# A change to a kernel

A Trainium2 kernel in raw Bass. Each change is traced through the code before it is run; then its result is given, and at the end why.

## The inputs

From the reference program:

~~~python
D_MODEL = 1024
BATCH = 1
SEQ = 512
DEPTH = 1
EPS = 1e-6
ROPE_THETA = 500000.0
ROT_FRAC = 4
GLA_HEADS = 4
GLA_DK = 64
GLA_DV = 128
GLA_GATE_RANK = 16
GLA_TAU = 16.0
GLA_CHUNK = 64
DSA_HEADS = 8
DSA_HD = 64
IDX_HEADS = 8
IDX_DIM = 64
DSA_TOPK_MAX = 256
Q_BLOCK = 128
N_GROUPS = 4
EXPERTS_PER_GROUP = 8
N_EXPERTS = N_GROUPS * EXPERTS_PER_GROUP
EXPERT_TOPK = 2
D_EXPERT = D_MODEL // 4
N_BRANCHES = 2
N_MOD = 6
GLA_QK = GLA_HEADS * GLA_DK
GLA_V = GLA_HEADS * GLA_DV
DSA_W = DSA_HEADS * DSA_HD
IDX_Q = IDX_HEADS * IDX_DIM
SPLIT_SIZES = (GLA_QK, GLA_QK, GLA_V, GLA_V, GLA_GATE_RANK,
               DSA_W, DSA_W, DSA_W, IDX_Q, IDX_DIM, IDX_HEADS,
               N_BRANCHES * D_MODEL)
D_IN = sum(SPLIT_SIZES)
kernel_name = "hybrid_gla_dsa_hmoe_block"
_drawn_inputs = setup_inputs
def setup_inputs(seed: int = 0) -> dict:
    key = jax.random.key(seed)
    ks = jax.random.split(key, 32)
    D = D_MODEL
    def nrm(k, shape, scale):
        return jax.random.normal(k, shape, jnp.float32) * scale
    def gain(k, n):
        return 1.0 + 0.02 * jax.random.normal(k, (DEPTH, n), jnp.float32)
    return {
        "x": nrm(ks[0], (BATCH, SEQ, D), 1.0),
        "c": nrm(ks[1], (BATCH, D), 1.0),
        "positions": jnp.broadcast_to(jnp.arange(SEQ, dtype=jnp.int32), (BATCH, SEQ)),
        "w_ada": nrm(ks[2], (DEPTH, D, N_MOD * D), 0.2 * D ** -0.5),
        "b_ada": nrm(ks[3], (DEPTH, N_MOD * D), 0.02),
        "g_pre_mix": gain(ks[4], D),
        "g_post_mix": gain(ks[5], D),
        "g_pre_ffn": gain(ks[6], D),
        "g_post_ffn": gain(ks[7], D),
        "w_in": nrm(ks[8], (DEPTH, D, D_IN), D ** -0.5),
        "w_gla_a2": nrm(ks[9], (DEPTH, GLA_GATE_RANK, GLA_QK), GLA_GATE_RANK ** -0.5),
        "b_gla_a": nrm(ks[10], (DEPTH, GLA_QK), 0.1),
        "g_gla_out": gain(ks[11], GLA_DV),
        "g_idx_k": gain(ks[12], IDX_DIM),
        "w_proj_gla": nrm(ks[13], (DEPTH, GLA_V, D), GLA_V ** -0.5),
        "w_proj_dsa": nrm(ks[14], (DEPTH, DSA_W, D), DSA_W ** -0.5),
        "w_out": nrm(ks[15], (DEPTH, D, D), D ** -0.5),
        "w_router_g": nrm(ks[16], (DEPTH, D, N_GROUPS), D ** -0.5),
        "b_router_g": nrm(ks[17], (DEPTH, N_GROUPS), 0.01),
        "w_router_e": nrm(ks[18], (DEPTH, D, N_EXPERTS), D ** -0.5),
        "b_router_e": nrm(ks[19], (DEPTH, N_EXPERTS), 0.01),
        "w_e_gate": nrm(ks[20], (DEPTH, N_EXPERTS, D, D_EXPERT), D ** -0.5),
        "w_e_up": nrm(ks[21], (DEPTH, N_EXPERTS, D, D_EXPERT), D ** -0.5),
        "w_e_down": nrm(ks[22], (DEPTH, N_EXPERTS, D_EXPERT, D), D_EXPERT ** -0.5),
    }
def setup_inputs(seed=0):
    import zlib
    import numpy as np
    out = dict(_drawn_inputs(seed))
    spreads = {}
    factors = {'g_pre_mix': 4.93,
     'g_post_mix': 8.0,
     'g_pre_ffn': 2.994,
     'g_post_ffn': 8.0,
     'b_gla_a': 5.221,
     'g_gla_out': 7.908,
     'g_idx_k': 6.909,
     'b_router_g': 5.991,
     'b_router_e': 5.545}
    for name, (base, spread) in spreads.items():
        noise = np.random.default_rng([zlib.crc32(name.encode()), seed]).standard_normal(out[name].shape)
        drawn = base * np.exp(spread * noise) if base else spread * noise
        out[name] = __import__('jax').numpy.asarray(drawn.astype(out[name].dtype))
    for name, factor in factors.items():
        out[name] = (out[name] * factor).astype(out[name].dtype)
    return out
~~~

## The kernel

This version passes the check below. Parts that the changes do not touch are left out, as marked.

~~~python
from contextlib import ExitStack
import numpy as np
import concourse.bass as bass
from concourse import mybir
ALU = mybir.AluOpType
ACT = mybir.ActivationFunctionType
F32 = mybir.dt.float32
F32R = mybir.dt.float32r
BF16 = mybir.dt.bfloat16
I32 = mybir.dt.int32
U32 = mybir.dt.uint32
AX = mybir.AxisListType
P = 128
D = 1024
SEQ = 512
TT = SEQ // P
# ... lines 17 to 20 left out
HEADS, HD = 8, 64
TOPK = min(256, SEQ // 4)
ROT = HD // 4
HALF = ROT // 2
THETA = 500000.0
GROUPS, PER_GROUP = 4, 8
NE = GROUPS * PER_GROUP
# ... lines 28 to 39 left out
NPAIR = NE // 2
OWN_DOWN = NPAIR - 3
NOV = 16
NOVP = NOV // 2
NPALL = NPAIR + NOVP
NONE = 2048.0
NU = TT * PAIRS
MOE_G = ("G", "S0")
# ... lines 48 to 53 stand in the diff
WELEM = 3 * D * DE // P
class Bank:
    def __init__(self, full, free):
        self.full, self.free, self.at = full, free, {}
# ... lines 58 to 61 left out
def layer(nc, x, c, positions, w_ada, b_ada, g_pre_mix, g_post_mix, g_pre_ffn, g_post_ffn, w_in,
# ... lines 63 to 65 left out
    y_dram = nc.dram_tensor("y_dram", (2 * SEQ, D), F32, kind="Internal").ap()
# ... lines 67 to 77 left out
    with ExitStack() as ctx:
        place = {}
        def sb(name, shape, dt=F32):
            place[name] = (nc.sbuf_base + 31) // 32 * 32
            return ctx.enter_context(nc.sbuf_tensor(name, shape, dt))
        def rounded(name, n):
            return nc.alloc_sbuf_tensor_at(name + "_r", [P, n], F32R, offset=place[name])
        def sem(name):
            return ctx.enter_context(nc.semaphore(name))
        arena = sb("arena", [P, 4 * WELEM])
        yc = arena[:, 4 * 4096:6 * 4096].rearrange("p (t w n) -> p t w n", t=TT, w=2)
        qs_mem = sb("qs_mem", [P, 4096])
# ... lines 90 to 108 left out
        sig_mem = sb("sig_mem", [P, 4096])
# ... lines 110 to 114 left out
        yb = sig_mem[:, 0:2048].rearrange("p (b n) -> p b n", b=2)
# ... lines 116 to 119 left out
        last_hot = sig_mem[:, 3584:4096].rearrange("p (t n) -> p t n", t=TT)
# ... lines 121 to 125 left out
        gla_mem = sb("gla_mem", [P, 3072])
# ... lines 127 to 136 left out
        w_rt = sb("w_rt", [P, KD, GROUPS + NE])
        ident = sb("ident", [P, P])
        ones = sb("ones", [P, P])
        ones_b = sb("ones_b", [P, P], BF16)
# ... lines 141 to 152 left out
        c32 = sb("c32", [P, KD, 32])
# ... lines 154 to 161 left out
        rtmp_mem = sb("rtmp_mem", [P, HEADS * ROT])
        rtmp = rtmp_mem[:, :].rearrange("p (h r) -> p h r", h=HEADS)
        st = sb("st", [P, 64])
        wi = sb("wi", [P, TT, 8])
# ... lines 166 to 178 left out
        rt = rtmp_mem[:, 0:64].rearrange("p (a t) -> p a t", t=TT)
        el = sb("el", [P, NE])
        pen = sb("pen", [P, NE])
        e12 = sb("e12", [P, 2, TT, NE])
        em = sb("em", [P, TT, NE], BF16)
# ... lines 184 to 225 left out
        down_sets = [[area[2][:, 0:2048], area[2][:, 2048:4096]], [mk_mem[:, :], qs_mem[:, 0:2048]], [qs_mem[:, 2048:4096], gla_mem[:, 0:2048]]]
        lo_hot = [gla_r[:, 2304 + 256 * t:2560 + 256 * t].rearrange("p (w n) -> p w n", w=2) for t in range(TT - 1)]
# ... lines 228 to 240 stand in the diff
        shift_n, scale_n = modT[:, 1, 8:16], st[:, 48:56]
        sgn = nsin[:, :, :].rearrange("p t h -> p (t h)")
        iota_lo2 = rope[:, :, :, :].rearrange("p a t h -> p (a t h)")
        tables = sb("tables", [P, 2, NPALL], U32)
        src_i, dst_i = tables[:, 0, :], tables[:, 1, :]
        idx_c = sb("idx_c", [P, 2], U32)
        spos = sb("spos", [P, 2, TT])
        iota_hi = sb("iota_hi", [P, NOVP + 1])
        iota_lo = sb("iota_lo", [P, P])
# ... lines 250 to 254 left out
        ps, bank = {}, {}
        for n in names:
            ps[n] = ctx.enter_context(nc.psum_tensor("ps" + n, [P, 512], F32))
# ... lines 258 to 291 left out
        ge_in, ge_out, em_ready, pos_ready = (sem(n) for n in ("ge_in", "ge_out", "em_ready", "pos_ready"))
# ... lines 293 to 296 left out
        xg_in = [sem("xg_in0"), sem("xg_in1")]
        idx_set, silu_ready, act_ready, actT_ready, yb_ready = (
# ... lines 299 to 306 stand in the diff
        fsq_in, ex_sub = sem("fsq_in"), sem("ex_sub")
        hot_ready = sem("hot_ready")
        dve_choice, pool_choice = sem("dve_choice"), sem("pool_choice")
        signed, lo2 = {2: 1, 3: 3}, 2
        taken, hot2, columns = {2: 1, 3: 4}, 2, {2: 3, 3: 5}
# ... lines 312 to 317 stand in the diff
        items += [("in", O_IQ), ("in", O_DK), ("in", O_DQ), ("in", O_DV), ("in", O_GQ), ("in", O_GG), ("in", O_GV)]
        items += [("in", O_BG), ("in", O_BG + D), ("proj", 0), ("in", O_BG + 512), ("in", O_BG + D + 512), ("proj", 1)]
# ... lines 320 to 329 left out
        def filled(eng, turn, name=None):
            name = name or where[turn]
            eng.wait_ge(bank[name].full, bank[name].at[turn] + 1)
            return ps[name], bank[name].free
        @block.tensor
        def _(pe):
            def take(name, turn):
                n = bank[name].turn(turn)
                if n:
                    pe.wait_ge(bank[name].free, n)
                return ps[name]
# ... lines 341 to 691 left out
            def all_ranks():
                s = take("S1", "all_ranks")
                for tt in range(TT):
# ... lines 695 to 701 stand in the diff
                if tt < 2:
# ... lines 703 to 712 left out
                if tt == TT - 1:
                    last.then_inc(bank["S1"].full, 1)
            def more_slots():
# ... lines 716 to 722 stand in the diff
                if tt == 2:
                    pe.wait_ge(pool_choice, hot2)
                else:
                    pe.wait_ge(hot_ready, min(tt, 2) + 1)
# ... lines 727 to 757 left out
            base = {n: len(b.at) - (n in ("T0", "T1")) for n, b in bank.items()}
            moe_base.update(base)
            def turn_rows(j, b, loads):
                pe.wait_ge(xg_in[b], 16 * (loads + 1))
                for half in range(2):
                    name = f"T{half}"
                    pe.wait_ge(bank[name].free, base[name] + j)
# ... lines 765 to 768 left out
            def ffn_gate_rows():
                pe.wait_ge(spread_rows, 2)
                for n in range(2):
                    pe.wait_ge(bank[f"A{n}"].free, gf_turn[n])
                    nc.tensor.matmul(ps[f"A{n}"][:, :], ones[:, :], diag_e[:, n * 512:(n + 1) * 512], start=True, stop=True).then_inc(bank[f"A{n}"].full, 1)
            def gate_up_product(j, b, z, loads, g, g_turn, half_pair=None):
                pe.wait_ge(bank[g].free, base[g] + g_turn)
                pe.wait_ge(we_in[z], 16 * 4 * (loads + 1))
                for k in range(KD):
# ... lines 778 to 780 left out
                    for q, w in enumerate(gu_sets[z]):
                        gu = w.rearrange("p (g k f) -> p g k f", g=2, k=KD)[:, :, k, :]
# ... lines 783 to 794 stand in the diff
                for q in range(2):
                    last = nc.tensor.transpose(ps["O"][:, q * P:(q + 1) * P], aact[:, b, q * P:(q + 1) * P], ident[:, :])
                last.then_inc(bank["O"].full, 1)
            def down_product(j, b, z, loads):
                pe.wait_ge(actT_ready, j + 1)
                pe.wait_ge(wd_in[z], 16 * 2 * (loads + 1))
                for n in range(2):
                    name = f"A{n}"
                    pe.wait_ge(bank[name].free, base[name] + j)
# ... lines 804 to 808 left out
            for j in range(NPAIR):
# ... lines 810 to 814 left out
                if j == NPAIR - 1:
                    pe.wait_ge(slot_ready, 2)
                    n_ov = pe.value_load(ovi[0:1, NOV:NOV + 1], min_val=0, max_val=NOV // 2)
# ... lines 818 to 821 left out
                if j == 0:
# ... lines 823 to 832 stand in the diff
                    turn_rows(NPAIR + v, 0, NPAIR // 2 - 1 + v)
# ... lines 834 to 857 stand in the diff
                sp.dma_start(x_in[:, tt, :], x_v[:, tt, :]).then_inc(ld_x[tt], 16)
            vecs = (g_pre_mix, g_pre_ffn, g_post_mix, g_post_ffn)
            for n, v in enumerate(vecs):
# ... lines 861 to 865 left out
            def load(n):
# ... lines 867 to 869 left out
                dst, s = slot_of(it), ring_in[n % 4]
                if it[0] == "ada":
                    grp, q = it[1:]
                    sp.dma_start(dst.rearrange("p (k n) -> p k n", k=2), ada_v[:, 2 * q:2 * q + 2, grp * 2048:(grp + 1) * 2048]).then_inc(s, 16)
                elif it[0] == "in":
                    sp.dma_start(dst.rearrange("p (k n) -> p k n", k=KD), win_v[:, :, it[1]:it[1] + 512]).then_inc(s, 16)
                elif it[0] == "proj":
                    w = dst.rearrange("p (b k n) -> p b k n", b=2, k=4)
                    for b, src in enumerate((pg_v, pd_v)):
                        sp.dma_start(w[:, b, :, :], src[:, :, it[1] * 512:(it[1] + 1) * 512]).then_inc(s, 16)
                else:
                    sp.dma_start(dst.rearrange("p (k n) -> p k n", k=KD), wo_v[:, :, it[1] * 512:(it[1] + 1) * 512]).then_inc(s, 16)
# ... lines 882 to 884 left out
            for q in range(4):
                sp.dma_start(iq_slot[:, 2 * q:2 * q + 2, :], win_v[:, 2 * q:2 * q + 2, O_IQ:O_IQ + 512]).then_inc(yc_in[q], 16)
# ... lines 887 to 911 left out
            def first_gate_up(q):
                for n, src in enumerate((w_e_gate, w_e_up)):
                    dst = gu_sets[0][q][:, 2048 * n:2048 * (n + 1)].rearrange("p (k f) -> p k f", k=KD)
# ... lines 915 to 937 left out
            def third_gate_up(n):
                for q in range(2):
                    src = (weg_v, weu_v)[n]
                    sp.dma_start(gu_sets[2][q][:, 2048 * n:2048 * (n + 1)], src[4 + q]).then_inc(we_in[2], 16)
# ... lines 942 to 958 left out
            for j in range(NPAIR - 2, NPAIR):
                z = j % 3
                sp.wait_ge(bank[MOE_G[(j - 3) % 2]].full, moe_base[MOE_G[(j - 3) % 2]] + (j - 3) // 2 + 1)
                for half in range(2):
                    part = slice(1024 * half, 1024 * (half + 1))
                    for q in range(2):
                        for n, src in enumerate((weg_v, weu_v)):
                            sp.dma_start(gu_sets[z][q][:, 2048 * n:2048 * (n + 1)][:, part], src[2 * j + q][:, part]).then_inc(we_last[j - (NPAIR - 2)] if half else we_in[z], 16)
                pair_down(j)
            y_v = y_dram.rearrange("(w t p) n -> t p w n", w=2, p=P)
            sp.wait_ge(slot_ready, 2)
            n_ov = sp.value_load(ovi[0:1, NOV:NOV + 1], min_val=0, max_val=NOV // 2)
            with sp.If(n_ov > 0):
                with sp.Fori(0, n_ov) as v:
                    e_a = sp.value_load(ovi[0:1, bass.ds(2 * v, 1)], min_val=0, max_val=NE - 1)
# ... lines 974 to 981 stand in the diff
                sp.wait_ge(fin_ready, tt + 1)
                sp.dma_start(out_v[:, tt, :], x1(tt)).then_inc(out_done, 16)
            for half in range(2):
                part = slice(512 * half, 512 * (half + 1))
                sp.wait_ge(fin_ready, TT + half)
                sp.dma_start(out_v[:, TT - 1, part], x1(TT - 1)[:, part]).then_inc(out_done, 16)
            sp.wait_ge(out_done, 16 * (TT + 1))
        @block.gpsimd
        def _(pool):
            def step(ins):
                pstep_n[0] += 1
                ins.then_inc(pstep, 1)
                pool.wait_ge(pstep, pstep_n[0])
# ... lines 995 to 1094 left out
            def index(table, which, j, count):
                pool.tensor_copy(idx_c[:, which:which + 1], table[:, bass.ds(j, 1)]).then_inc(idx_set, 1)
                pool.wait_ge(idx_set, count)
                pool.sem_inc(pstep, 1)
# ... lines 1099 to 1111 stand in the diff
                    gather(src_i[:, j:j + 1], j % 2)
                if j == 1:
                    pool.tensor_tensor(diag_e.rearrange("p (k n) -> p k n", k=KD), ident[:, :].unsqueeze(1).broadcast_to([P, KD, P]),
# ... lines 1115 to 1137 stand in the diff
            for tt in range(TT):
                act.wait_ge(ld_x[tt], 16)
# ... lines 1140 to 1147 left out
            nc.scalar.activation(rope[:, 2, :, :], rope[:, 0, :, :], ACT.Sin, scale=0.5).then_inc(sin_out, 1)
            for k in range(0, KD, 2):
                t, free = filled(act, ("x", k))
                nc.scalar.copy(hT[:, k, :], t[:, :]).then_inc(free, 1)
                act.wait_ge(free, bank[where[("x", k)]].at[("x", k)] + 1)
                act.sem_inc(hraw, 1)
            def mod_row(grp):
# ... lines 1155 to 1159 left out
                nc.scalar.copy(mrow[:, :], a[:, :]).then_inc(mrow_ready, 1)
# ... lines 1161 to 1165 left out
            def split_hi(key, q=None):
                src, _, hi = splits[key]
                part = slice(None) if q is None else slice(1024 * q, 1024 * (q + 1))
                nc.scalar.copy(hi[:, part], src[:, part]).then_inc(hi_ready, 4 if q is None else 1)
# ... lines 1170 to 1387 left out
            def store_rows(tt):
# ... lines 1389 to 1391 left out
                nc.scalar.activation(xn2[:, tt % 2, :].rearrange("p (k q) -> p q k", k=KD), x1(tt).rearrange("p (q k) -> p q k", k=KD), ACT.Copy,
                                     scale=st[:, 60 + tt:61 + tt]).then_inc(xn2_ready, 1)
# ... lines 1394 to 1433 left out
            x1_root(3)
# ... lines 1435 to 1441 stand in the diff
                    g, free = filled(act, ("gf", n), f"A{n}")
                    nc.scalar.copy(gfb[:, n * 512:(n + 1) * 512], g[:, :]).then_inc(free, 1)
            def rows_taken(j, b, scale=scale2, shift=shift2):
                act.wait_ge(bank["T1"].full, moe_base["T1"] + j + 1)
# ... lines 1446 to 1449 left out
            def gate_silu(j, b, g, g_turn):
                act.wait_ge(bank[g].full, moe_base[g] + g_turn + 1)
                nc.scalar.activation(gact[:, b, :], ps[g][:, 0:DE], ACT.Silu).then_inc(silu_ready, 1)
            def act_taken(j, b):
                act.wait_ge(bank["O"].full, moe_base["O"] + j + 1)
# ... lines 1455 to 1465 stand in the diff
            act.wait_ge(ge_in, 1)
            nc.scalar.activation(gp[:, :, 0:GROUPS], gp[:, :, 0:GROUPS], ACT.Exp)
            nc.scalar.activation(rt[:, 4, :], rt[:, 3, :], ACT.Exp).then_inc(ge_out, 1)
            for j in range(NPAIR):
                if j:
                    rows_taken(j, j % 2)
# ... lines 1472 to 1480 stand in the diff
                if j == 1:
                    gate_copy()
                if 0 < j <= OWN_DOWN:
# ... lines 1484 to 1500 stand in the diff
                    n = tt + 20 * half
                    nc.scalar.activation(scratch2[:, 512 * half:512 * (half + 1)], ps[name][:, :], ACT.Square, accum_out=st[:, n:n + 1]).then_inc(fms_ready, 1)
            def rooted(tt):
                act.wait_ge(fsq_in, tt + 1)
                nc.scalar.activation(st[:, 8 + tt:9 + tt], st[:, 4 + tt:5 + tt], ACT.Sqrt).then_inc(fsq_ready, 1)
# ... lines 1506 to 1513 stand in the diff
            dn = [0]
            def step(ins):
                dn[0] += 1
                ins.then_inc(dstep, 1)
                dve.wait_ge(dstep, dn[0])
# ... lines 1519 to 1535 left out
            for bits in (2 ** 8, 2 ** 18, None):
                part = round(rest * bits) / bits if bits else rest
# ... lines 1538 to 1943 left out
            scale_x1(3)
# ... lines 1945 to 1952 stand in the diff
            dve.sem_inc(free, 1)
            step(V.tensor_tensor(gp[:, :, 0:GROUPS], gp[:, :, 0:GROUPS], top[:, :, 0:1].broadcast_to([P, TT, GROUPS]), ALU.subtract))
            step(V.tensor_tensor(rt[:, 3, :], etop[:, :, 1], etop[:, :, 0], ALU.subtract))
            dve.sem_inc(ge_in, 1)
            x_e, cum, base_d = (cnt[:, n, :] for n in range(3))
            def more_positions():
# ... lines 1959 to 1964 stand in the diff
                step(V.tensor_tensor(x_m, n_e.unsqueeze(2).broadcast_to([P, NE, SEQ // SLOT]), thr[:, :].unsqueeze(1).broadcast_to([P, NE, SEQ // SLOT]), ALU.is_gt))
                step(V.tensor_reduce(x_e, x_m, AX.X, ALU.add))
                step(V.tensor_tensor_scan(cum, ones[:, 0:NE], x_e, 0.0, ALU.mult, ALU.add))
# ... lines 1968 to 1975 left out
                pos = spos[:, :, :].rearrange("p w t -> p (w t)")
                names = rowid[:, :, :, :].rearrange("p w t a -> p (w t) a")
                nn = 2 * TT
                step(V.tensor_tensor(hi_ge[:, :, :], pos.unsqueeze(2).broadcast_to([P, nn, NOVP + 1]), iota_hi[:, :].unsqueeze(1).broadcast_to([P, nn, NOVP + 1]), ALU.is_ge))
# ... lines 1980 to 1985 stand in the diff
                step(V.tensor_tensor(ovc[:, :, :], iotaf[:, 0:NOV].unsqueeze(2).broadcast_to([P, NOV, NE]), cum.unsqueeze(1).broadcast_to([P, NOV, NE]), ALU.is_ge))
                step(V.tensor_reduce(ovf[:, 0:NOV], ovc[:, :, :], AX.X, ALU.add))
                step(V.tensor_scalar(ovf[:, 0:NOV], ovf[:, 0:NOV], float(NE - 1), None, ALU.min))
                step(V.tensor_scalar(cnt[:, 5, 0:NOV // 2], iotaf[:, 0:NOV // 2], 2.0, None, ALU.mult))
                step(V.tensor_tensor(cnt[:, 6, 0:NOV // 2], cnt[:, 5, 0:NOV // 2], cum[:, NE - 1:NE].broadcast_to([P, NOV // 2]), ALU.is_lt))
                step(V.tensor_reduce(ovf[:, NOV:NOV + 1], cnt[:, 6, 0:NOV // 2], AX.X, ALU.add))
# ... lines 1992 to 1997 stand in the diff
                dve.sem_inc(slot_ready, 1)
            def choice_weights():
                dve.wait_ge(ge_out, 1)
                step(V.tensor_reduce(rt[:, 7, :], gp[:, :, 0:GROUPS], AX.X, ALU.add))
                step(V.tensor_scalar(rt[:, 8, :], rt[:, 4, :], 1.0, None, ALU.add))
# ... lines 2003 to 2018 stand in the diff
                for q in range(4):
                    shifted(h2g[:, b, q, :], ps["T0"][:, q * P:(q + 1) * P], q, h2g_ready[0], scale, shift)
                dve.wait_ge(h2g_ready[0], 4 * j + 4)
                dve.sem_inc(bank["T0"].free, 1)
            def gated(j, b, g, g_turn):
                dve.wait_ge(silu_ready, j + 1)
                dve.wait_ge(bank[g].full, moe_base[g] + g_turn + 1)
                V.tensor_tensor(aact[:, b, :].rearrange("p (k q) -> p q k", k=2), gact[:, b, :].rearrange("p (q k) -> p q k", k=2),
# ... lines 2027 to 2040 stand in the diff
                if j < 2:
                    gated(j, j, MOE_G[j], 0)
            more_positions()
            for j in range(2, NPAIR):
# ... lines 2045 to 2077 stand in the diff
                    dve.wait_ge(fms_ready, 2 * tt + half + 1)
                    step(V.tensor_tensor(yc[:, tt, 1, part], ps[name][:, :], gfb[:, part], ALU.mult))
# ... lines 2080 to 2082 left out
            def final(tt):
                dve.wait_ge(fsq_ready, tt + 1)
# ... lines 2085 to 2092 stand in the diff
                if tt < 2:
                    both_choices(tt + 2)
# ... lines 2095 to 2099 left out
def kernel(**inputs):
# ... lines 2101 to 2106 left out
    for name in _INS:
        a = _np.ascontiguousarray(inputs[name])
        arrays[f"in_{name}_dram"] = a
        args.append(nc.dram_tensor(f"in_{name}_dram", a.shape, _mybir.dt.from_np(a.dtype), kind="ExternalInput").ap())
    for i, (shape, dtype) in enumerate(_OUTS):
        dt = _mybir.dt.from_np(_np.dtype(dtype))
        args.append(nc.dram_tensor(f"out_{i}_dram", shape, dt, kind="ExternalOutput").ap())
# ... lines 2114 to 2117 left out
~~~

## The check

Each version is built for the chip and then run in the instruction-level simulator with its race detector on. The run must end, and the outputs must be finite and agree with the reference within bounds. A version can fail by a data race, a semaphore race, a deadlock, NaN or inf, wrong values, a read of memory that it has not written, or a refusal by the build. The simulator fills memory that was never written with NaN and refuses most reads of bytes that still belong to an earlier tile. The race detector takes semaphore waits and drains, with what follows from them, as order. Queue order serves between TensorE's matmuls and transposes, except in the row-tile case below; on another engine it does not order a compute instruction's write after an earlier compute instruction's read, whatever the distance. It also counts as data races, when nothing orders them, two engines on one PSUM bank and 32-partition quadrant, reads included; two matmuls from different row tiles of one tiling mode into one bank and quadrant; and two Pool instructions in which different Q7 cores both read or both write the same 16 partitions, the cores being counted from each operand's start partition. A wait on an engine's compute instruction covers its earlier compute instructions. Most reads of SBUF or PSUM bytes last written under another tensor's name are refused, padding included.

## Change 1, to the kernel above

~~~diff
--- before.py
+++ after.py
@@ -48,6 +48,7 @@
 INDEX_ROUNDS = (0, 0, 0, 0, 4, 3, 4, 3, 4, 2, 0, 0)
 UNIT_ROUNDS = (5, 2, 3, 2, 3, 2, 2, 1, 2, 2, 2, 2, 0, 0, 0, 0)
 OV_LOADS = len(range(1, NPAIR, 3))
+W_AT = (TT + 1) * NE
 WITH_PRODUCT = (0, 2, 4, 5, 6, 8, 9, 10)
 INSIDE = (1, 3, 7, 11)
 GLA_AT = 8
@@ -228,13 +229,22 @@
         lo_hot.append(rounded("c32", 2 * P)[:, :].rearrange("p (w n) -> p w n", w=2))
         hi_hot = gla_r[:, 2048:2304].rearrange("p (t w a n) -> p t w a n", t=TT, w=2, a=2)
         first_hot = kv[:, 0:512].rearrange("p (t n) -> p t n", t=TT)
-        last_two = w_rt[:, :, :].rearrange("p k n -> p (k n)")[:, 0:P]
+        next_hot = [c32[:, :, :].rearrange("p k n -> p (k n)").rearrange("p (t n) -> p t n", t=2),
+                    w_rt[:, :, :].rearrange("p k n -> p (k n)")[:, 0:2 * P].rearrange("p (t n) -> p t n", t=2)]
+        hots = ([next_hot[t // 2][:, t % 2, :] for t in range(TT)], [last_hot[:, t, :] for t in range(TT)])
+        member_w = gla_mem[:, 2048:2048 + 2 * TT * NPAIR].rearrange("p (w t n) -> p w t n", w=2, t=TT)
+        lo_one = [v.bitcast(F32) for v in lo_hot]
+        wslot = rtmp_mem[:, 64:64 + NPALL]
+        w_col = rtmp_mem[:, 64 + NPALL:65 + NPALL]
+        y_over = qs_mem[:, 3072:4096]
         first_in = wi[:, :, 0:2]
-        last_pos, last_in = (wi[:, :, n:n + 2].rearrange("p t w -> p w t") for n in (2, 4))
+        last_pos, last_in, next_pos = (wi[:, :, n:n + 2].rearrange("p t w -> p w t") for n in (2, 4, 6))
+        both_pos = (next_pos, last_pos)
         rtmp2 = rtmp_mem[:, 64:128].rearrange("p (w e) -> p w e", w=2)
         in_pair = lg[:, 0:2 * NPAIR].rearrange("p (w n) -> p w n", w=2)
         hi_ge = sig_mem[:, 896:896 + 2 * TT * (NOVP + 1)].rearrange("p (c n) -> p c n", c=2 * TT)
         hi_d = sig_mem[:, 3712:3712 + 2 * TT * NOVP].rearrange("p (c n) -> p c n", c=2 * TT)
+        hi_w2 = sig_mem[:, 3776:3776 + 2 * TT * NOVP].rearrange("p (c n) -> p c n", c=2 * TT)
         hi_hot2 = sig_r[:, 3584:3584 + 4 * TT * NOVP].rearrange("p (c a n) -> p c a n", c=2 * TT, a=2)
         lo_hot2 = sig_r[:, 1024:2048].rearrange("p (c n) -> p c n", c=2 * TT)
         shift_b = gla_mem[:, 2048:3072].rearrange("p (k n) -> p k n", k=KD)
@@ -299,8 +309,8 @@
             sem(n) for n in ("idx_set", "silu_ready", "act_ready", "actT_ready", "yb_ready"))
         y_stored, yb_act = [sem("y_stored0"), sem("y_stored1")], sem("yb_act")
         yc_in = [sem(f"yc_in{t}") for t in range(TT)]
-        fw_ready, fss_ready, fms_ready, fsq_ready, fin_ready, out_done = (
-            sem(n) for n in ("fw_ready", "fss_ready", "fms_ready", "fsq_ready", "fin_ready", "out_done"))
+        fss_ready, fms_ready, fsq_ready, fin_ready, out_done = (
+            sem(n) for n in ("fss_ready", "fms_ready", "fsq_ready", "fin_ready", "out_done"))
         dstep, pstep, h2m_ready, xg_clear = (sem(n) for n in ("dstep", "pstep", "h2m_ready", "xg_clear"))
         c32_ready, lnv_ready, lnq_ready = (sem(n) for n in ("c32_ready", "lnv_ready", "lnq_ready"))
         we_last = [sem("we_last0"), sem("we_last1")]
@@ -312,6 +322,9 @@
         hi_ready, lo_ready = sem("hi_ready"), sem("lo_ready")
         sum_full = sem("sum_full")
         where, moe_base = {}, {}
+        EARLY = ((0, 0), (0, 1), (1, 0), (1, 1), (2, 1))
+        def stored_before(j):
+            return (j + 1) // 2 + j % 2
         sum_banks = ((("T0", NPAIR), ("T1", NPAIR)), (("S1", None), ("G", NPAIR // 2)), (("O", NPAIR), ("S0", NPAIR // 2)), (("A0", NPAIR), ("A1", NPAIR)))
         block = ctx.enter_context(nc.Block())
         items = [("ada", 0, q) for q in range(4)]
@@ -695,7 +708,11 @@
                     for i in range(tt + 1):
                         nc.tensor.matmul(s[:, tt * NE:(tt + 1) * NE], (upto_b if i == tt else ones_b)[:, :], em[:, i, :], start=(i == 0), stop=(i == tt))
                 for i in range(TT):
-                    last = nc.tensor.matmul(s[:, TT * NE:(TT + 1) * NE], ones_b[:, :], em[:, i, :], start=(i == 0), stop=(i == TT - 1))
+                    nc.tensor.matmul(s[:, TT * NE:(TT + 1) * NE], ones_b[:, :], em[:, i, :], start=(i == 0), stop=(i == TT - 1))
+                pe.wait_ge(ge_in, 2)
+                for tt in range(TT):
+                    for w in range(2):
+                        last = nc.tensor.matmul(s[:, W_AT:W_AT + NPAIR], lo_one[tt][:, w, :], member_w[:, w, tt, :], start=(tt == 0 and w == 0), stop=(tt == TT - 1 and w == 1))
                 last.then_inc(bank["S1"].full, 1)
             def slots(tt):
                 s = take("S1", "slots") if tt == 0 else ps["S1"]
@@ -716,7 +733,9 @@
                 s = take("S1", "more_slots")
                 pe.wait_ge(pos_ready, TT)
                 for n in range(2 * TT):
-                    last = nc.tensor.matmul(s[:, 0:2 * NOVP], lo_hot2[:, n, :], hi_hot2[:, n, :, :].rearrange("p a n -> p (a n)"), start=(n == 0), stop=(n == 2 * TT - 1))
+                    nc.tensor.matmul(s[:, 0:2 * NOVP], lo_hot2[:, n, :], hi_hot2[:, n, :, :].rearrange("p a n -> p (a n)"), start=(n == 0), stop=(n == 2 * TT - 1))
+                for n in range(2 * TT):
+                    last = nc.tensor.matmul(s[:, 2 * NOVP:3 * NOVP], lo_hot2[:, n, :].bitcast(F32), hi_w2[:, n, :], start=(n == 0), stop=(n == 2 * TT - 1))
                 last.then_inc(bank["S1"].full, 1)
             router_bias()
             def first_rows(tt, halves=(0, 1)):
@@ -783,12 +802,25 @@
                         last = nc.tensor.matmul(ps[g][64 * q:64 * q + 64, :].rearrange("p (g f) -> p g f", g=2), h2g[:, b, k, 64 * q:64 * q + 64], gu,
                                                 start=(k == 0), stop=(k == KD - 1))
                 last.then_inc(bank[g].full, 1)
-            def turn_last_hot():
-                pe.wait_ge(hot_ready, TT)
-                s = take("S1", "last_hot")
+            def turn_hot(n):
+                pe.wait_ge(hot_ready, TT + n)
+                s = take("S1", ("hot", n))
                 for tt in range(TT):
-                    last = nc.tensor.transpose(s[:, tt * P:(tt + 1) * P], last_hot[:, tt, :], ident[:, :])
+                    last = nc.tensor.transpose(s[:, tt * P:(tt + 1) * P], hots[n][tt], ident[:, :])
                 last.then_inc(bank["S1"].full, 1)
+            def next_part(tt, half):
+                name = sum_banks[tt][half][0]
+                nc.tensor.matmul(ps[name][:, :], hots[0][tt], yb[:, 0, 512 * half:512 * (half + 1)], start=True, stop=False)
+            def next_parts():
+                pe.wait_ge(yb_ready, NPAIR - 1)
+                pe.wait_ge(yb_act, NPAIR - 1)
+                for tt, half in EARLY:
+                    name, turns = sum_banks[tt][half]
+                    if name == "S1":
+                        take("S1", "sum")
+                    else:
+                        pe.wait_ge(bank[name].free, base[name] + turns)
+                    next_part(tt, half)
             def turn_act(j, b):
                 pe.wait_ge(act_ready, j + 1)
                 pe.wait_ge(bank["O"].free, base["O"] + j)
@@ -823,10 +855,12 @@
                     ffn_gate_rows()
                 if 0 < j <= OWN_DOWN:
                     down_product(j - 1, (j - 1) % 2, (j - 1) % 3, (j - 1) // 3)
-                if j == 4:
-                    turn_last_hot()
+                if j in (4, 5):
+                    turn_hot(j - 4)
                 if j >= OWN_DOWN:
                     turn_act(j, j % 2)
+                    if j == NPAIR - 1:
+                        next_parts()
                     down_product(j, j % 2, j % 3, j // 3)
             with pe.If(n_ov > 0):
                 with pe.Fori(0, n_ov) as v:
@@ -834,24 +868,32 @@
                     gate_up_product(NPAIR + v, 0, 1, OV_LOADS + v, "G", NPAIR // 2 + v)
                     turn_act(NPAIR + v, 0)
                     down_product(NPAIR + v, 0, 1, OV_LOADS + v)
-            def last_part(tt):
+                for tt, half in EARLY:
+                    name, turns = sum_banks[tt][half]
+                    if name not in ("S0", "S1"):
+                        pe.wait_ge(bank[name].free, base[name] + turns + n_ov)
+                        next_part(tt, half)
+            def last_part(tt, stop):
                 for half, (name, turns) in enumerate(sum_banks[tt]):
-                    if name == "S1":
-                        take("S1", "sum")
-                    else:
-                        pe.wait_ge(bank[name].free, base[name] + turns + (0 if name == "S0" else n_ov))
-                    if half:
-                        pe.wait_ge(yb_act, NPAIR)
-                    nc.tensor.matmul(ps[name][:, :], last_hot[:, tt, :], yb[:, 1, 512 * half:512 * (half + 1)], start=True, stop=False)
-            def other_part(tt):
-                pe.wait_ge(fss_ready, tt + 1)
+                    if (tt, half) not in EARLY:
+                        pe.wait_ge(bank[name].free, base[name] + turns + n_ov)
+                        next_part(tt, half)
+                    pe.wait_ge(yb_act if half else yb_ready, NPAIR)
+                    last = nc.tensor.matmul(ps[name][:, :], hots[1][tt], yb[:, 1, 512 * half:512 * (half + 1)], start=False, stop=stop)
+                return last
+            def other_part(tt, which, stop):
                 for half, (name, _) in enumerate(sum_banks[tt]):
-                    last = nc.tensor.matmul(ps[name][:, :], ident[:, :], yc[:, tt, 0, 512 * half:512 * (half + 1)], start=False, stop=True)
-                last.then_inc(sum_full, 1)
-            pe.wait_ge(yb_ready, NPAIR)
-            for tt in range(TT):
-                last_part(tt)
-                other_part(tt)
+                    for w in which:
+                        last = nc.tensor.matmul(ps[name][:, :], ident[:, :], yc[:, tt, w, 512 * half:512 * (half + 1)], start=False, stop=(stop and w == which[-1]))
+                return last
+            for tt in range(2):
+                pe.wait_ge(yc_in[tt], 16 * 2)
+                other_part(tt, (0, 1), False)
+                last_part(tt, True).then_inc(sum_full, 1)
+            for tt in range(2, TT):
+                last_part(tt, False)
+                pe.wait_ge(fss_ready, tt - 1)
+                other_part(tt, (0,), True).then_inc(sum_full, 1)
         @block.sync
         def _(sp):
             for tt in range(TT):
@@ -974,8 +1016,9 @@
                     e_b = sp.value_load(ovi[0:1, bass.ds(2 * v + 1, 1)], min_val=0, max_val=NE - 1)
                     next_gate_up(1, e_a, e_b, "G", NPAIR // 2 + v)
                     next_down(1, e_a, e_b, NPAIR + v)
-            sp.wait_ge(y_stored[1], 16 * (NPAIR // 2))
-            sp.wait_ge(y_stored[0], 16 * (NPAIR // 2 + n_ov))
+            sp.wait_ge(bank["S0"].full, moe_base["S0"] + (NPAIR - 3) // 2 + 1)
+            sp.wait_ge(y_stored[1], 16 * (NPAIR // 2 + 1))
+            sp.wait_ge(y_stored[0], 16 * (NPAIR // 2 - 1 + n_ov))
             for tt in range(TT):
                 sp.dma_start(yc[:, tt, :, :], y_v[tt]).then_inc(yc_in[tt], 16)
             for tt in range(TT - 1):
@@ -1099,13 +1142,13 @@
             def gather(column, b):
                 pool.indirect_dma_start(out=xg[:, b, :], out_offset=None, in_=xn_dram, in_offset=bass.IndirectOffsetOnAxis(ap=column, axis=0),
                                         bounds_check=SEQ - 1, oob_is_err=False).then_inc(xg_in[b], 16)
-            def scatter(column, b):
-                pool.indirect_dma_start(out=y_dram, out_offset=bass.IndirectOffsetOnAxis(ap=column, axis=0), in_=yb[:, b, :], in_offset=None,
+            def scatter(column, b, src=None):
+                pool.indirect_dma_start(out=y_dram, out_offset=bass.IndirectOffsetOnAxis(ap=column, axis=0), in_=yb[:, b, :] if src is None else src, in_offset=None,
                                         bounds_check=2 * SEQ - 1, oob_is_err=False).then_inc(y_stored[b], 16)
             def rows_done(j):
                 pool.wait_ge(yb_ready, j + 1)
                 pool.wait_ge(yb_act, j + 1)
-            for j in range(NPAIR + 2):
+            for j in range(NPAIR + 1):
                 if 0 < j < NPAIR:
                     if j >= 2:
                         pool.wait_ge(bank["T1"].full, moe_base["T1"] + j - 1)
@@ -1115,23 +1158,25 @@
                                        gatev[:, 1, :].unsqueeze(2).broadcast_to([P, KD, P]), ALU.mult).then_inc(spread_rows, 1)
                 if j == 4:
                     pool.wait_ge(slot_ready, 2)
-                    scatter(dst_i[:, NPAIR - 1:NPAIR], 1)
+                    for n in range(NPAIR - 2, NPAIR):
+                        scatter(dst_i[:, n:n + 1], 1)
                 if j >= 3:
                     rows_done(j - 3)
                     if j >= 4:
-                        pool.wait_ge(y_stored[(j - 3) % 2], 16 * ((j - 2) // 2))
+                        pool.wait_ge(y_stored[(j - 3) % 2], 16 * stored_before(j - 3))
                     scatter(dst_i[:, j - 3:j - 2], (j - 3) % 2)
             pool.wait_ge(slot_ready, 2)
             n_ov = pool.value_load(ovi[0:1, NOV:NOV + 1], min_val=0, max_val=NOV // 2)
             with pool.If(n_ov > 0):
                 with pool.Fori(0, n_ov) as v:
                     pool.wait_ge(bank["T1"].full, moe_base["T1"] + NPAIR + v - 1)
-                    index(src_i, 0, NPAIR + v, 2 * v + 1)
+                    index(src_i, 0, NPAIR + v, 3 * v + 1)
                     gather(idx_c[:, 0:1], 0)
+                    pool.tensor_copy(w_col, wslot[:, bass.ds(NPAIR + v, 1)]).then_inc(idx_set, 1)
                     rows_done(NPAIR + v)
-                    pool.wait_ge(y_stored[0], 16 * (NPAIR // 2 + v))
-                    index(dst_i, 1, NPAIR + v, 2 * v + 2)
-                    scatter(idx_c[:, 1:2], 0)
+                    pool.wait_ge(y_stored[0], 16 * (NPAIR // 2 - 1 + v))
+                    index(dst_i, 1, NPAIR + v, 3 * v + 3)
+                    scatter(idx_c[:, 1:2], 0, y_over)
         @block.scalar
         def _(act):
             scratch = kv[:, 0:D]
@@ -1435,7 +1480,7 @@
             store_rows(2)
             store_rows(3)
             def gate_copy():
-                filled(act, "slots", "S1")
+                filled(act, "all_ranks", "S1")
                 act.wait_ge(hot_ready, TT - 1)
                 act.wait_ge(pool_choice, columns[3])
                 for n in range(2):
@@ -1455,11 +1500,11 @@
                 nc.scalar.copy(actT[:, b, :, :], ps["O"][:, 0:DE].rearrange("p (k n) -> p k n", k=2)).then_inc(actT_ready, 1)
                 act.wait_ge(actT_ready, j + 1)
                 act.sem_inc(bank["O"].free, 1)
-            def y_right(j, b, stores):
+            def y_right(j, b, stores, weight=None, dst=None):
                 act.wait_ge(bank["A1"].full, moe_base["A1"] + j + 1)
                 if stores is not None:
                     act.wait_ge(y_stored[b], 16 * stores)
-                nc.scalar.copy(yb[:, b, 512:1024], ps["A1"][:, :]).then_inc(yb_act, 1)
+                nc.scalar.activation(yb[:, b, 512:1024] if dst is None else dst, ps["A1"][:, :], ACT.Copy, scale=wslot[:, j:j + 1] if weight is None else weight).then_inc(yb_act, 1)
                 act.wait_ge(yb_act, j + 1)
                 act.sem_inc(bank["A1"].free, 1)
             rows_taken(0, 0, scale_n, shift_n)
@@ -1472,9 +1517,9 @@
                 if j == 2:
                     act.wait_ge(yb_ready, 1)
                 if 2 <= j <= OWN_DOWN + 1:
-                    y_right(j - 2, j % 2, (j - 1) // 2 if j >= 3 else None)
+                    y_right(j - 2, j % 2, stored_before(j - 2) if j >= 3 else None)
                 if j > OWN_DOWN:
-                    y_right(j - 1, (j - 1) % 2, j // 2)
+                    y_right(j - 1, (j - 1) % 2, stored_before(j - 1))
                 if j == NPAIR - 1:
                     n_ov = act.value_load(ovi[0:1, NOV:NOV + 1], min_val=0, max_val=NOV // 2)
                 gate_silu(j, j % 2, MOE_G[j % 2], j // 2)
@@ -1484,17 +1529,15 @@
                     act_taken(j - 1, (j - 1) % 2)
                 if j >= OWN_DOWN:
                     act_taken(j, j % 2)
-            y_right(NPAIR - 1, 1, NPAIR // 2)
+            y_right(NPAIR - 1, 1, stored_before(NPAIR - 1))
             with act.If(n_ov > 0):
                 with act.Fori(0, n_ov) as v:
                     rows_taken(NPAIR + v, 0)
                     gate_silu(NPAIR + v, 0, "G", NPAIR // 2 + v)
                     act_taken(NPAIR + v, 0)
-                    y_right(NPAIR + v, 0, NPAIR // 2 + v)
+                    act.wait_ge(idx_set, 3 * v + 2)
+                    y_right(NPAIR + v, 0, NPAIR // 2 - 1 + v, w_col, y_over[:, 512:1024])
             scratch2 = stage_mem[:, 0:D]
-            def first_choice(tt):
-                act.wait_ge(yc_in[tt], 16 * 2)
-                nc.scalar.activation(yc[:, tt, 0, :], yc[:, tt, 0, :], ACT.Copy, scale=rt[:, 9, tt:tt + 1]).then_inc(fw_ready, 1)
             def square(tt):
                 act.wait_ge(sum_full, tt + 1)
                 for half, (name, _) in enumerate(sum_banks[tt]):
@@ -1506,8 +1549,6 @@
             nc.scalar.activation(st[:, 44:45], st[:, 34:35], ACT.Sqrt)
             for tt in range(TT):
                 square(tt)
-                if tt < 2:
-                    first_choice(tt + 2)
                 rooted(tt)
         @block.vector
         def _(dve):
@@ -1945,8 +1986,9 @@
             route(3)
             position(3)
             first_slots(3)
-            step(V.tensor_tensor(last_in, e12[:, :, :, NE - 2], e12[:, :, :, NE - 1], ALU.subtract))
-            step(V.tensor_tensor(last_pos, last_in, spos[:, :, :], ALU.mult))
+            for n, pos in enumerate(both_pos):
+                step(V.tensor_tensor(last_in, e12[:, :, :, NE - 4 + 2 * n], e12[:, :, :, NE - 3 + 2 * n], ALU.subtract))
+                step(V.tensor_tensor(pos, last_in, spos[:, :, :], ALU.mult))
             s, free = filled(dve, "slots", "S1")
             V.tensor_scalar(tables[:, :, 0:NPAIR], s[:, 0:2 * NPAIR].rearrange("p (a n) -> p a n", a=2), -1.0, NONE, ALU.mult, ALU.add).then_inc(slot_ready, 1)
             dve.wait_ge(slot_ready, 1)
@@ -1959,6 +2001,7 @@
                 s, free = filled(dve, "all_ranks", "S1")
                 ranks = s[:, 0:TT * NE].rearrange("p (t e) -> p t e", t=TT)
                 n_e = s[:, TT * NE:(TT + 1) * NE]
+                step(V.tensor_copy(wslot[:, 0:NPAIR], s[:, W_AT:W_AT + NPAIR]))
                 filled(dve, ("gf", 1), "A1")
                 for b in range(2):
                     dve.wait_ge(xn2_stored[b], 32)
@@ -1980,6 +2023,7 @@
                 step(V.tensor_tensor(hi_d[:, :, :], hi_ge[:, :, 0:NOVP], hi_ge[:, :, 1:NOVP + 1], ALU.subtract))
                 for a in range(2):
                     step(V.tensor_tensor(hi_hot2[:, :, a, :], hi_d[:, :, :], names[:, :, a:a + 1].broadcast_to([P, nn, NOVP]), ALU.mult))
+                step(V.tensor_tensor(hi_w2[:, :, :], hi_d[:, :, :], rt[:, 9:11, :].rearrange("p w t -> p (w t)").unsqueeze(2).broadcast_to([P, nn, NOVP]), ALU.mult))
                 step(V.tensor_reduce(hi_n, hi_ge[:, :, :], AX.X, ALU.add))
                 step(V.scalar_tensor_tensor(lo_n, hi_n, -float(P), pos, ALU.mult, ALU.add))
                 V.tensor_tensor(lo_hot2[:, :, :], lo_n.unsqueeze(2).broadcast_to([P, nn, P]), iota_lo2.unsqueeze(1).broadcast_to([P, nn, P]), ALU.is_equal).then_inc(pos_ready, 1)
@@ -1992,6 +2036,7 @@
                 step(V.tensor_copy(ovi[:, 0:NOV + 1], ovf[:, 0:NOV + 1]))
             def more_experts():
                 s, free = filled(dve, "more_slots", "S1")
+                step(V.tensor_copy(wslot[:, NPAIR:], s[:, 2 * NOVP:3 * NOVP]))
                 step(V.tensor_scalar(tables[:, :, NPAIR:], s[:, 0:2 * NOVP].rearrange("p (a n) -> p a n", a=2), -1.0, NONE, ALU.mult, ALU.add))
                 dve.sem_inc(free, 1)
                 step(V.memset(yb[:, 1, :], 0.0))
@@ -2003,16 +2048,19 @@
                 step(V.tensor_tensor(rt[:, 7, :], rt[:, 7, :], rt[:, 8, :], ALU.mult))
                 step(V.reciprocal(rt[:, 9, :], rt[:, 7, :]))
                 step(V.tensor_tensor(rt[:, 10, :], rt[:, 9, :], rt[:, 4, :], ALU.mult))
-            def last_slots():
+                pair_of = e12[:, :, :, :].rearrange("p w t (n a) -> p w t n a", a=2)
+                step(V.tensor_tensor(member_w, pair_of[:, :, :, :, 0], pair_of[:, :, :, :, 1], ALU.subtract))
+                V.tensor_tensor(member_w, member_w, rt[:, 9:11, :].unsqueeze(3).broadcast_to([P, 2, TT, NPAIR]), ALU.mult).then_inc(ge_in, 1)
+            def last_slots(n):
                 for tt in range(TT):
-                    for w in range(2):
-                        part = last_hot[:, tt, :] if w == 0 else last_two
-                        step(V.tensor_scalar(part, iota_lo[:, :], last_pos[:, w, tt:tt + 1], rt[:, 9 + w, tt:tt + 1], ALU.is_equal, ALU.mult))
-                    step(V.tensor_tensor(last_hot[:, tt, :], last_hot[:, tt, :], last_two, ALU.add))
+                    step(V.tensor_scalar(hots[n][tt], iota_lo[:, :], both_pos[n][:, 0, tt:tt + 1], None, ALU.is_equal))
+                    step(V.scalar_tensor_tensor(hots[n][tt], iota_lo[:, :], both_pos[n][:, 1, tt:tt + 1], hots[n][tt], ALU.is_equal, ALU.add))
                 dve.sem_inc(hot_ready, 1)
-            def last_turned():
-                s, free = filled(dve, "last_hot", "S1")
-                step(V.tensor_copy(last_hot[:, :, :], s[:, :].rearrange("p (t n) -> p t n", t=TT)))
+            def hot_turned(n):
+                s, free = filled(dve, ("hot", n), "S1")
+                for half in range(2):
+                    dst = last_hot[:, 2 * half:2 * half + 2, :] if n else next_hot[half]
+                    step(V.tensor_copy(dst, s[:, 256 * half:256 * (half + 1)].rearrange("p (t n) -> p t n", t=2)))
                 dve.sem_inc(free, 1)
             def rows_taken(j, b, scale=scale2, shift=shift2):
                 dve.wait_ge(bank["T0"].full, moe_base["T0"] + j + 1)
@@ -2027,14 +2075,15 @@
                                 ps[g][:, DE:2 * DE].rearrange("p (q k) -> p q k", k=2), ALU.mult).then_inc(act_ready, 1)
                 dve.wait_ge(act_ready, j + 1)
                 dve.sem_inc(bank[g].free, 1)
-            def y_left(j, b, stores):
+            def y_left(j, b, stores, weight=None, dst=None):
                 dve.wait_ge(bank["A0"].full, moe_base["A0"] + j + 1)
                 if stores is not None:
                     dve.wait_ge(y_stored[b], 16 * stores)
-                V.tensor_copy(yb[:, b, 0:512], ps["A0"][:, :]).then_inc(yb_ready, 1)
+                V.tensor_scalar(yb[:, b, 0:512] if dst is None else dst, ps["A0"][:, :], wslot[:, j:j + 1] if weight is None else weight, None, ALU.mult).then_inc(yb_ready, 1)
                 dve.wait_ge(yb_ready, j + 1)
                 dve.sem_inc(bank["A0"].free, 1)
             rows_taken(0, 0, scale_n, shift_n)
+            choice_weights()
             for j in range(3):
                 if j:
                     rows_taken(j, j % 2)
@@ -2045,33 +2094,28 @@
                 if j > 2:
                     rows_taken(j, j % 2)
                 if j <= OWN_DOWN + 1:
-                    y_left(j - 2, j % 2, (j - 1) // 2 if j >= 3 else None)
+                    y_left(j - 2, j % 2, stored_before(j - 2) if j >= 3 else None)
                 if j > OWN_DOWN:
-                    y_left(j - 1, (j - 1) % 2, j // 2)
+                    y_left(j - 1, (j - 1) % 2, stored_before(j - 1))
                 if j == NPAIR - 1:
                     n_ov = dve.value_load(ovi[0:1, NOV:NOV + 1], min_val=0, max_val=NOV // 2)
                 gated(j, j % 2, MOE_G[j % 2], j // 2)
                 if j == 2:
                     more_experts()
-                    choice_weights()
-                if j == 3:
-                    last_slots()
-                if j == 5:
-                    last_turned()
-            y_left(NPAIR - 1, 1, NPAIR // 2)
+                if j in (3, 4):
+                    last_slots(j - 3)
+                if j in (5, 6):
+                    hot_turned(j - 5)
+            y_left(NPAIR - 1, 1, stored_before(NPAIR - 1))
             with dve.If(n_ov > 0):
                 with dve.Fori(0, n_ov) as v:
                     rows_taken(NPAIR + v, 0)
                     gated(NPAIR + v, 0, "G", NPAIR // 2 + v)
-                    y_left(NPAIR + v, 0, NPAIR // 2 + v)
+                    dve.wait_ge(idx_set, 3 * v + 2)
+                    y_left(NPAIR + v, 0, NPAIR // 2 - 1 + v, w_col, y_over[:, 0:512])
             def both_choices(tt):
-                y = yc[:, tt, :, :]
-                if tt < 2:
-                    dve.wait_ge(yc_in[tt], 16 * 2)
-                    step(V.tensor_scalar(y[:, 0, :], y[:, 0, :], rt[:, 9, tt:tt + 1], None, ALU.mult))
-                else:
-                    dve.wait_ge(fw_ready, tt - 1)
-                V.scalar_tensor_tensor(y[:, 0, :], y[:, 1, :], rt[:, 10, tt:tt + 1], y[:, 0, :], ALU.mult, ALU.add).then_inc(fss_ready, 1)
+                dve.wait_ge(yc_in[tt], 16 * 2)
+                V.tensor_tensor(yc[:, tt, 0, :], yc[:, tt, 0, :], yc[:, tt, 1, :], ALU.add).then_inc(fss_ready, 1)
             def scaled(tt):
                 for half, (name, _) in enumerate(sum_banks[tt]):
                     part = slice(512 * half, 512 * (half + 1))
@@ -2085,8 +2129,6 @@
                 step(V.reciprocal(st[:, 12 + tt:13 + tt], st[:, 8 + tt:9 + tt]))
                 for part in (slice(0, D),) if tt < TT - 1 else (slice(0, 512), slice(512, D)):
                     V.scalar_tensor_tensor(x1(tt)[:, part], yc[:, tt, 1, part], st[:, 12 + tt:13 + tt], x1(tt)[:, part], ALU.mult, ALU.add).then_inc(fin_ready, 1)
-            both_choices(0)
-            both_choices(1)
             for tt in range(TT):
                 scaled(tt)
                 root(tt)
~~~

### Trace

1. Hunks in order.
- `W_AT = 160`: columns 160:176 of bank S1.
- New views: `next_hot` on c32 and w_rt; `member_w` = gla_mem 2048:2176; `lo_one` = F32 bitcast of `lo_hot`; `wslot` = rtmp_mem 64:88; `w_col` = 88:89; `y_over` = qs_mem 3072:4096; `next_pos` = wi 6:8; `hi_w2` = sig_mem 3776:3840.
- `fw_ready` removed; `EARLY` and `stored_before` added.
- PE: `all_ranks` gains a wait `ge_in >= 2` and 8 matmuls; `more_slots` gains 8; `turn_hot(n)` at j=4,5; `next_parts` at j=15; the final sums are reordered.
- SP: new wait on S0.full, new `y_stored` counts.
- Pool: loop to 16, two scatters at j=4, overflow copy to `w_col`, scatter from `y_over`.
- ACT: `gate_copy` waits on "all_ranks"; `y_right` scales by `wslot`; `first_choice` removed.
- DVE: two position sets, `wslot` copies, `hi_w2`, `member_w`, `choice_weights` moved forward, `last_slots(n)`, `hot_turned(n)`, `y_left` scales, `both_choices` only adds.

2. Names and bytes of the PE operands. `lo_hot[0..2]` are views of `gla_r` and `lo_hot[3]` of "c32_r"; `bitcast` keeps the tensor, so `lo_one` is read under the writer's name. `lo_hot2` is written by DVE under `sig_r` and read the same way. `member_w` overwrites the bytes of `hi_hot` (gla_r 2048:2304). Is PE's `slots` read finished? DVE passes `filled(dve, "slots", "S1")` before `choice_weights`, and that increment sits on the last slots matmul. DVE writes `member_w` under gla_mem and PE reads it under gla_mem after `ge_in >= 2`. `shift_b` covers the same bytes; its uses are left out. Both new matmul groups have two F32 operands and `[128,16]` or `[128,8]` fp32 outputs inside one bank.

3. `ge_in`: the first increment is `dve.sem_inc(ge_in, 1)`, the second follows `dve.wait_ge(ge_out, 1)`, which follows ACT's wait for 1. The values 1 and 2 are therefore distinct events. Is there a cycle? `choice_weights` needs ACT's Exp, which follows ACT's `rows_taken(0)`; that needs T1 from `first_rows`. DVE's own `rows_taken(0)` comes before the increment. The call site of `all_ranks` is left out; if it precedes `first_rows` on PE the run hangs, and the printed lines do not show that order.

4. S1 written-bits. The group at 160:176 opens with `start=True` after the groups at 0:160 have closed. The Trainium skill, PSUM — Partial Sum Buffer, states that such a matmul clears the bank's bits but leaves the data, so the ranks survive. The same holds for 16:24 in `more_slots`.

5. `wslot`. DVE writes 0:16 in `more_positions`, before `y_left(0)` at j=2, through `step`. ACT's first read is `y_right(0)` at j=2, after `act.wait_ge(yb_ready, 1)`, which covers DVE's earlier copy. Columns 16:24 are written before `sem_inc(slot_ready, 1)` reaches 2, which Pool waits for. `rtmp2` overlaps 64:128; its users are left out. `hi_w2` sits after `hi_d` (3712:3776) and inside `last_hot` (3584:4096). `last_slots(1)` at j=4 overwrites it after `filled(dve, "more_slots", "S1")` at j=2. `last_slots(0)` writes c32 after "all_ranks" was seen full, so PE's `lo_one[3]` read is done.

6. `y_stored` counts. `stored_before`: 0→0, 1→2, 2→1, 3→3, 12→6, 13→8, 14→7, 15→9. Semaphore 0 receives pairs 0,2,…,12, which is 7 scatters. Semaphore 1 receives two zero scatters plus pairs 1,…,13, which is 9 scatters. The Pool loop ends at j=16 with pair 13. SP waits 16·9 and 16·(7+n_ov). `y_left(14)` waits 7 on b=0 and `y_left(15)` waits 9 on b=1. All of these are reachable. Can 32 on semaphore 1 be met early? The third scatter is issued only after Pool itself waits for 32 at j=4, so no.

7. `idx_set` per overflow trip: 3v+1 (src index), 3v+2 (`w_col` copy), 3v+3 (dst index, issued after `rows_done`, which needs the readers that waited for 3v+2). The next trip's `w_col` write follows `rows_done(16+v)`. `y_over` overlaps `down_sets[2]`, last read by `down_product(14)`; `y_left(16)` waits on A0.full of trip 16, a later PE instruction.

8. `hot_ready` and S1 turns. The old wait was TT=4 for one `last_slots`; now the waits are 4 and 5. `turn_hot(1)` at PE j=5 takes S1 after `hot_turned(0)` at DVE j=5, which follows `gated(5)`, whose gate-up product PE issued earlier in j=5. `hot_turned(1)` at DVE j=6 needs only `turn_hot(1)`. No cycle is visible here.

9. `next_parts` at j=15, after `turn_act(15)`. It waits for `yb_ready` and `yb_act` ≥ 15, so pair 14 is in `yb[:,0]`. DVE's `y_left(14)` needs `down_product(14)`, issued at PE j=14, and the scatter of pair 12. Banks: T0 and T1 need base+16 (`rows_taken(15)`), G needs base+8 (`gated(14)`), and S0 needs base+8 (`gated(15)`, which `turn_act(15)` also needed). Visibility of `hots[0]`: `take("S1","sum")` waits for the free after `hot_turned(1)`, and `yb_ready >= 15` already covers both copies. Is O touched while ACT copies it? (2,0) is not in EARLY, so O is written later, after O.free base+16+n_ov.

10. Overflow path. T0, T1 and G are overwritten by the overflow trips, then restarted with `start=True` after free ≥ base+turns+n_ov. `yb[:,0]` still holds pair 14 because the overflow output goes to `y_over`. S0 and S1 stay open and untouched: the printed calls use "G", O, A0/A1 and T0/T1. The early partial sums in T0, T1 and G are overwritten by PE only, in PE order. The conditional waits sit inside `pe.If`.

11. `yc` load. `yc` = arena 16384:24576. The old count on `y_stored[1]` included later pairs and so implied more progress. Now it implies pair 13 stored. The added wait is S0.full ≥ base+7, which is gate-up 13. What lives in that range? `WELEM` = 3·1024·256/128 = 6144, so the arena holds 24576 elements, or six 4096 areas. `down_sets[0]` uses `area[2]`, and pair 15 uses z=0 for down and gate-up, pair 14 z=2, pair 13 z=1. Waiting for pair 13 fits `yc` covering `gu_sets[1]`, which the overflow also uses (z=1), with SP's `y_stored[0]` count covering those trips. The definition of `gu_sets` is left out.

12. Final sums. For tt=0,1 the order is next part (start), `yc` w=0 and w=1, then last part (stop); `last_part` returns the half-1 matmul, which is last in PE order. DVE's `scaled(tt)` overwrites `yc[:,tt,1]` after `fms_ready`, which follows `sum_full`, so PE's new read of w=1 is done. For tt=2,3 `fss_ready` counts 1 and 2 against waits `tt - 1` = 1 and 2. Does `scaled(2)` overwrite `yc[:,2,1]` before `both_choices(2)` reads it? It waits for `fms_ready`, which follows `sum_full` and PE's `fss_ready` wait. The removed ACT wait on `yc_in` now sits in `both_choices`. Rows for pairs 14 and 15 in y_dram are zeros from j=4; each slot row carries its weight.

13. `gate_copy` now waits for "all_ranks", which follows PE's last read of `member_w` and `lo_one`. DVE's `filled(dve, ("gf",1), "A1")` waits on PE's `ffn_gate_rows`. `ffn_gate_rows` at j=0 is unchanged.

14. Weighing. No printed line gives a certain fault. Possible ones, in order of meeting: a hang if `all_ranks` precedes `first_rows` (step 3), a name or order conflict on the reused gla_mem or rtmp_mem bytes (steps 2, 5), and an early `yc` load over live weights (step 11). The riskiest new access is the `yc` load, closed by the added S0.full wait together with the `y_stored` counts. The forecast is a pass.

Verdict before the run: it passes the check (chance of passing: 62 in 100).

### Result

The version passed the check.

## Why change 1 passed

A near version read memory that it had not written, or went out of bounds:

~~~text
RuntimeError: Attempt to read data for sbuf tensor gla_mem (id: 14) accessed memory that's potentially conflicting with
  - gla_mem_r_57 (line 85, 
~~~

From that version to this one (the hunks that bear on the fault; 4 others are left out):

~~~diff
--- before.py
+++ after.py
@@ -234,6 +234,5 @@
         hots = ([next_hot[t // 2][:, t % 2, :] for t in range(TT)], [last_hot[:, t, :] for t in range(TT)])
         member_w = gla_mem[:, 2048:2048 + 2 * TT * NPAIR].rearrange("p (w t n) -> p w t n", w=2, t=TT)
-        lo_one = [gla_mem[:, 2304 + 256 * t:2560 + 256 * t].rearrange("p (w n) -> p w n", w=2) for t in range(TT - 1)]
-        lo_one.append(c32[:, :, :].rearrange("p k n -> p (k n)").rearrange("p (w n) -> p w n", w=2))
+        lo_one = [v.bitcast(F32) for v in lo_hot]
         wslot = rtmp_mem[:, 64:64 + NPALL]
         w_col = rtmp_mem[:, 64 + NPALL:65 + NPALL]
@@ -247,5 +246,4 @@
         hi_d = sig_mem[:, 3712:3712 + 2 * TT * NOVP].rearrange("p (c n) -> p c n", c=2 * TT)
         hi_w2 = sig_mem[:, 3776:3776 + 2 * TT * NOVP].rearrange("p (c n) -> p c n", c=2 * TT)
-        lo_one2 = sig_mem[:, 1024:2048].rearrange("p (c n) -> p c n", c=2 * TT)
         hi_hot2 = sig_r[:, 3584:3584 + 4 * TT * NOVP].rearrange("p (c a n) -> p c a n", c=2 * TT, a=2)
         lo_hot2 = sig_r[:, 1024:2048].rearrange("p (c n) -> p c n", c=2 * TT)
@@ -738,5 +736,5 @@
                     nc.tensor.matmul(s[:, 0:2 * NOVP], lo_hot2[:, n, :], hi_hot2[:, n, :, :].rearrange("p a n -> p (a n)"), start=(n == 0), stop=(n == 2 * TT - 1))
                 for n in range(2 * TT):
-                    last = nc.tensor.matmul(s[:, 2 * NOVP:3 * NOVP], lo_one2[:, n, :], hi_w2[:, n, :], start=(n == 0), stop=(n == 2 * TT - 1))
+                    last = nc.tensor.matmul(s[:, 2 * NOVP:3 * NOVP], lo_hot2[:, n, :].bitcast(F32), hi_w2[:, n, :], start=(n == 0), stop=(n == 2 * TT - 1))
                 last.then_inc(bank["S1"].full, 1)
             router_bias()
~~~

The weak place was the stationary operand of the new weight matmuls. The one-hot tables exist as `lo_hot`, views of `gla_r` at 2304:3072 and of `rounded("c32", 2 * P)`. The new matmuls need them and `lo_hot2` as F32, to pair with the F32 `member_w` and `hi_w2`.

The deciding rule comes from the check: most reads of bytes last written under another tensor's name are refused. `lo_one = [v.bitcast(F32) for v in lo_hot]` changes the dtype and keeps the tensor, so PE reads under the alias name. `lo_hot2[:, n, :].bitcast(F32)` does the same for `sig_r`.

The near version sliced `gla_mem[:, 2304 + 256 * t:2560 + 256 * t]` instead. These are the same bytes under the base name. Its message reports a read for `gla_mem` conflicting with `gla_mem_r_57`. The message names the tensors and no instruction. Of the lines shown as differing, only `lo_one` touches `gla_mem`, which points to the `lo_one[tt][:, w, :]` matmul in `all_ranks` as the reader. `member_w` also reads `gla_mem`, in both versions, but DVE writes 2048:2176 under that name before `ge_in` reaches 2.

The near version's `c32` view and `lo_one2` over `sig_mem[:, 1024:2048]` have the same mismatch; their refusal is not run. This is the simulator's rule.

The trace in hindsight. Step 2 decided it: "`bitcast` keeps the tensor, so `lo_one` is read under the writer's name". The near version failed without it.

Step 8's "The old wait was TT=4 for one `last_slots`; now the waits are 4 and 5" holds. So do the totals in steps 6 and 11: `y_stored` gives 7 and 9 scatters, and the arena 24576 elements. Step 11 is false at "The old count on `y_stored[1]` included later pairs and so implied more progress": the old 8 were one zero scatter and pairs 1 to 13, so it implied pair 13 as the new 9 does. It was the old `y_stored[0]` count that included pair 14.

Steps 2, 3, 5 and 11 rested on left-out lines: the writers of `lo_hot`, the users of `shift_b` and `rtmp2`, the call site of `all_ranks`, and `gu_sets`. The pass settles the hang, the name conflicts and the `yc` load in the simulator only. Step 14 ranked the `yc` load riskiest; the recorded fault was the name read.

To carry over. When a change reads, in another dtype, SBUF bytes written through an alias placed with `alloc_sbuf_tensor_at`, check that the new view derives from the writer's tensor, as `.bitcast(F32)` does, and not from the base tensor at the same offsets.
